# A change to a kernel

A Trainium2 kernel in Tile. Each change is traced through the code before it is run; then its result is given, and at the end why.

## The inputs

From the reference program:

~~~python
D_MODEL = 1024
BATCH = 1
SEQ = 1024
DEPTH = 1
N_META = 16
GRID_W = 64
M_HEADS = 4
M_DV = 256
M_DK = 128
M_INNER = M_HEADS * M_DV
M_CONV = 3
M_CHUNK = 64
NA_HEADS = 8
NA_DH = 64
NA_INNER = NA_HEADS * NA_DH
NA_WIN_H_MAX = 8
NA_WIN_W = 16
NA_SEG_W = NA_WIN_W
NA_REGION_W = 2 * NA_WIN_W
N_BRANCH = 2
D_FF = 4 * D_MODEL
EPS = 1e-6
NEG_LOG_GATE = -1e9
OFF_MX = 0
OFF_MO = OFF_MX + M_INNER
OFF_MG = OFF_MO + M_INNER
OFF_Q = OFF_MG + 4 * M_HEADS
OFF_K = OFF_Q + NA_INNER
OFF_V = OFF_K + NA_INNER
OFF_G = OFF_V + NA_INNER
D_IN_PROJ = OFF_G + N_BRANCH * D_MODEL
kernel_name = "hybrid_mlstm_natten_block"
_first_inputs = setup_inputs
_narrow_inputs = setup_inputs
~~~

The reference program's inputs, by name, type and shape:

~~~text
x: float32 [1, 1024, 1024]
meta_tokens: float32 [16, 1024]
norm1_g: float32 [1024]
w_in: float32 [1024, 5648]
mlstm_conv_w: float32 [3, 1, 1024]
mlstm_conv_b: float32 [1024]
mlstm_wq: float32 [4, 256, 128]
mlstm_wk: float32 [4, 256, 128]
mlstm_gate_b: float32 [4, 4]
mlstm_norm_g: float32 [4, 256]
mlstm_skip: float32 [1024]
na_q_norm_g: float32 [64]
na_k_norm_g: float32 [64]
na_rpb: float32 [8, 15, 31]
na_meta_bias: float32 [8, 16]
w_branch_a: float32 [1024, 1024]
w_branch_b: float32 [512, 1024]
w_out: float32 [1024, 1024]
norm2_g: float32 [1024]
w_ff1: float32 [1024, 4096]
w_ff2: float32 [4096, 1024]
~~~

## The kernel

This version passes the check below. Parts that the changes do not touch are left out, as marked.

~~~python
from collections import deque
from contextlib import ExitStack
import numpy as np
import concourse.bass as bass
import concourse.tile as tile
from concourse import mybir
F32 = mybir.dt.float32
F32R = mybir.dt.float32r
AF = mybir.ActivationFunctionType
OP = mybir.AluOpType
PSUM = bass.MemoryType.PSUM
DRAM = bass.MemoryType.DRAM
D = 1024
S = 1024
NM = 16
L = S + NM
KC = 8
EPS = 1e-6
BIG = 1e30
NB3 = ((0, 256), (256, 384), (640, 400))
NB2 = ((NM, 512), (NM + 512, 512))
REG0 = (0, 8, 24, 32)
NSLOT = 44
FILL = (
# ... lines 25 to 34 left out
GS, GL = 6, 8
KB, FF = 2, 9
D2 = 2
NP_ = 2
AH1, AH2, NE1, NE2, ZH, BULK = 5, 2, 1, 5, 11, 3.0
TCARGS = dict(schedule_with_timeline_sim=True)
C_G1, C_G2, C_CW, C_CB, C_NG, C_SK, C_GQ, C_GK, C_GB, NCOL = 0, 8, 16, 40, 48, 56, 64, 65, 66, 67
K_ID, K_ON, K_CM, NCON = 0, 128, 256, 288
class Filler:
    def __init__(self):
        self.jobs = deque()
        self.done = set()
        self.debt = 0.0
        self.left = 0.0
        self.weight = 0.0
    def add(self, name, gen, cost):
        self.jobs.append((name, gen))
        self.left += cost
    def plan(self, weight):
        self.weight = weight
    def _step(self):
        name, gen = self.jobs[0]
        try:
            c = next(gen)
        except StopIteration:
            self.jobs.popleft()
            self.done.add(name)
            return 0.0
        self.left -= c
        return c
    def fill(self, us):
        self.debt += us
        while self.debt > 0 and self.jobs:
            self.debt -= self._step()
        if not self.jobs:
            self.debt = 0.0
    def share(self, w):
        us = self.left * min(1.0, w / max(self.weight, 1e-9))
        self.weight -= w
        self.fill(us)
    def need(self, name):
        while name not in self.done:
            self._step()
        self.debt = min(self.debt, 0.0)
class Load:
    def __init__(self):
        self.t = {"V": 0.0, "S": 0.0, "G": 0.0, "P": 0.0}
    def add(self, kind, ns):
        if kind == "P":
            self.t["P"] += ns
        else:
            self.t[kind] = max(self.t[kind], self.t["P"]) + ns
    def pick(self, options):
        return min(options, key=lambda o: max(self.t[o[0]], self.t["P"]) + o[1])
class Eng:
    FAST = ("tensor_copy", "tensor_scalar", "memset")
    def __init__(self, eng, kind, load):
        self._e, self._k, self._l = eng, kind, load
    def __getattr__(self, name):
        fn = getattr(self._e, name)
# ... lines 95 to 112 left out
class Weights:
    def __init__(self, nc, slot, raw, ahead, hi, lo):
        self.nc, self.slot, self.raw, self.ahead = nc, slot, raw, ahead
        self.hi, self.lo = hi, lo
        self.srcs = []
        self.raws = {}
        self.parts = {}
        self.n_dma = 0
        self.n_split = 0
    def add(self, src, n):
        self.srcs.append((src, n))
        return len(self.srcs) - 1
    def load_to(self, i):
        while self.n_dma <= min(i, len(self.srcs) - 1):
            src, n = self.srcs[self.n_dma]
            t = self.raw(f"wr{self.n_dma}")
            dst = t[:, 0:n * src.shape[-1]]
            if n > 1:
                dst = dst.rearrange("p (a b) -> p a b", a=n)
            self.nc.sync.dma_start(dst, src)
            self.raws[self.n_dma] = (t, n * src.shape[-1])
            self.n_dma += 1
    def split_to(self, i):
        while self.n_split <= min(i, len(self.srcs) - 1):
            j = self.n_split
            self.load_to(j + self.ahead)
            t, w = self.raws.pop(j)
            h = self.slot(f"wh{j}", F32R)
            l = self.slot(f"wl{j}", F32R)
            self.hi(h[:, 0:w], t[:, 0:w])
            self.lo(l[:, 0:w], t[:, 0:w], h[:, 0:w], 0.5)
            self.parts[j] = (h, l)
            self.n_split += 1
    def get(self, i, ahead=1):
        self.split_to(i + ahead)
        return self.parts.pop(i)
def build(tc, A, taps=None):
    nc = tc.nc
    taps = taps or {}
    load = Load()
    V, SC, GP, PE = (Eng(e, k, load) for e, k in ((nc.vector, "V"), (nc.scalar, "S"), (nc.gpsimd, "G"), (nc.tensor, "P")))
    dma = nc.sync.dma_start
    ctx = ExitStack()
    def tap(name, ap):
        if name in taps:
            dma(taps[name], ap)
    cp = ctx.enter_context(tc.tile_pool(name="const", bufs=1))
    sp = ctx.enter_context(tc.tile_pool(name="slots", bufs=NSLOT))
    psg = ctx.enter_context(tc.tile_pool(name="psg", bufs=2, space=PSUM))
    psx = ctx.enter_context(tc.tile_pool(name="psx", bufs=6, space=PSUM))
    dp = ctx.enter_context(tc.tile_pool(name="scratch", bufs=1, space=DRAM))
    qp = ctx.enter_context(tc.tile_pool(name="tiny", bufs=8))
    def slot(name, dt=F32):
        return sp.tile([128, L], dt, name=name, tag="S")
    def bank(name="x"):
        return psx.tile([128, 512], F32, name=name, tag="x")
    def gbank(name="g"):
        return psg.tile([128, 512], F32, name=name, tag="g")
    def tiny(n=1, name="tn"):
        return qp.tile([128, 8], F32, name=name, tag="tiny")[:, 0:n]
    def free(ap):
        n = 1
        for d in ap.shape[1:]:
            n *= d
        return n
    def copy(out, src, psum=False):
        n = free(out)
        k = load.pick([("V", 65 + n * (1.1 if psum else 0.55)), ("S", 90 + n * 0.85)])[0]
        if k == "V":
            V.tensor_copy(out, src)
        else:
            SC.copy(out, src)
    def either(n, bulk):
        return V if load.pick([("V", 65 + n * 1.15), ("G", (100 + n * 2.3) * bulk)])[0] == "V" else GP
    def rest(out, src, part, bulk=1.0):
        either(free(out), bulk).tensor_sub(out, src, part.bitcast(F32))
    def mm3(out, ah, al, bh, bl, first, last):
        PE.matmul(out, ah, bh, start=first, stop=False)
        PE.matmul(out, ah, bl, start=False, stop=False)
        PE.matmul(out, al, bh, start=False, stop=last)
    cols = cp.tile([128, NCOL], F32, name="cols")
    con = cp.tile([128, NCON], F32, name="con")
# ... lines 195 to 198 left out
    def load_x(t):
        if t == 0:
            dma(xt[0][NM:128, 0:D], A["x"][0:128 - NM, :])
            dma(xt[0][0:NM, 0:D], A["meta"])
        else:
            dma(xt[t][0:rows[t], 0:D], A["x"][t * 128 - NM:t * 128 - NM + rows[t], :])
# ... lines 205 to 211 left out
    ones_r = cp.tile([128, 128], F32R, name="ones_r")
    SC.copy(ones_r, con[:, K_ON:K_ON + 128])
    eps_t = cp.tile([128, 1], F32, name="eps")
    V.memset(eps_t, EPS)
    warm = cp.tile([128, 1], F32, name="warm")
    SC.activation(warm, eps_t, AF.Sqrt)
    def col(i):
        return cols[:, i:i + 1]
    F = Filler()
    W = Weights(nc, slot, slot, 1, copy, rest)
    def wcol(src, c0, kc, width=128):
        return W.add(src[:, c0:c0 + width].rearrange("(k p) c -> p k c", p=128), kc)
    def rstd(out, ss, n, p=128):
        m = ss.shape[-1]
        v = tiny(m, "rv")[0:p]
        a = tiny(m, "ra")[0:p]
        r = tiny(m, "rr")[0:p]
        V.tensor_scalar(v, ss, 1.0 / n, EPS, OP.mult, OP.add)
        SC.activation(a, v, AF.Sqrt)
        V.reciprocal(r, a)
        V.tensor_tensor(a, r, r, OP.mult)
        V.tensor_tensor(a, a, v, OP.mult)
        V.tensor_scalar(a, a, -0.5, 1.5, OP.mult, OP.add)
        V.tensor_tensor(out, r, a, OP.mult)
    w_in = A["w_in"]
    OFF_MO, OFF_MG, OFF_Q, OFF_K, OFF_V, OFF_G = 1024, 2048, 2064, 2576, 3088, 3600
# ... lines 238 to 260 left out
    ss = cp.tile([128, 16], F32, name="ss1")
    rs = cp.tile([128, 16], F32, name="rs1")
    junk = slot("junk")
    def norm1(t):
        p = rows[t]
        x_, s_, r_ = xt[t][0:p, 0:D], ss[0:p, t:t + 1], rs[0:p, t:t + 1]
        SC.activation(junk[0:p, 0:D], x_, AF.Square, accum_out=s_)
        rstd(r_, s_, D, p)
        V.tensor_scalar(x_, x_, r_, None, OP.mult)
    def transpose_group(ts):
        o = slice(ts[0] * 128, ts[-1] * 128 + rows[ts[-1]])
        n = o.stop - o.start
        for k in range(KC):
            pt = bank("pt")
            for t in ts:
                c = t * 128 - o.start
                PE.transpose(pt[:, c:c + rows[t]], xt[t][0:rows[t], k * 128:(k + 1) * 128], ident[0:rows[t], 0:rows[t]])
            g = col(C_G1 + k)
            SC.activation(xh[k][:, o], pt[:, 0:n], AF.Identity, scale=g)
            V.scalar_tensor_tensor(xl[k][:, o], pt[:, 0:n], g, xh[k][:, o].bitcast(F32), OP.mult, OP.subtract)
# ... lines 281 to 292 left out
    for src, dst in ((0, 0), (4, 64), (8, 32), (12, 96)):
        src, dst = slice(src, src + 4), slice(dst, dst + 4)
# ... lines 295 to 297 left out
    def gemm_block(wh, wl, n0, n, ks=KC, act=(xh, xl), off=0):
        ps = gbank()[:, 0:n]
        m = slice(n0 - off, n0 - off + n)
        for k in range(ks):
            c = slice(k * 128, (k + 1) * 128)
            mm3(ps, wh[:, c], wl[:, c], act[0][k][:, m], act[1][k][:, m], k == 0, k == ks - 1)
            yield 3 * n * 0.000422
        return ps
    def gemm_in(wi, blocks, evac, ks=KC, act=(xh, xl), off=0, ahead=1):
        wh, wl = W.get(wi, ahead)
        for b, (n0, n) in enumerate(blocks):
            ps = yield from gemm_block(wh, wl, n0, n, ks, act, off)
            evac(b, n0, n, ps)
    def run(gen):
        while True:
            try:
                next(gen)
            except StopIteration as e:
                return e.value
    xm = {}
    def job_xm(j):
        xm[j] = slot(f"xm{j}")
        yield from gemm_in(w_mx[j], NB3, lambda b, n0, n, ps: copy(xm[j][:, n0:n0 + n], ps, True))
    tmo = {}
    def job_mo(j):
        tmo[j] = slot(f"tmo{j}")
        yield from gemm_in(w_mo[j], NB2, lambda b, n0, n, ps: SC.activation(
            tmo[j][:, n0 - NM:n0 - NM + n], ps, AF.Tanh, scale=0.5))
    msp = ExitStack()
    mp = msp.enter_context(tc.tile_pool(name="m", bufs=2))
    masks = mp.tile([128, 256], F32, name="masks", bufs=1)
    R = 36
# ... lines 330 to 337 left out
        ts = ((2, 3, 4), (5, 6, 7, 8), ())[b]
# ... lines 339 to 349 left out
    tm = mp.tile([128, 8, 4, 2, 4], F32, name="tm", bufs=1)
    kam = mp.tile([NM, 4], F32, name="kam", bufs=1)
    decb = mp.tile([128, 8, 8], F32, name="decb", bufs=1)
    rowd = dp.tile([8, S], F32, name="rowd")
    decd = dp.tile([8, 8], F32, name="decd")
    yad = dp.tile([8, 128, S], F32, name="yad")
    def gate_math():
# ... lines 357 to 359 left out
        ch = lambda t, p=slice(0, R): t[p, NM:L].rearrange("p (c t) -> p c t", t=128)
# ... lines 361 to 379 left out
        sc = mp.tile([R, 4, 8], F32, name="gsc", bufs=1)
# ... lines 381 to 396 left out
        dm = mp.tile([R, 1], F32, name="dm", bufs=1)
# ... lines 398 to 417 left out
    LI, WI, KA, GI = 0, 1, 2, 3
    def conv(u, e):
        j = 2 * u + e
        x_, c_ = xm[j], slot(f"xc{j}")
        SC.activation(c_, x_, AF.Identity, scale=col(C_CW + 8 + j), bias=col(C_CB + j))
        V.scalar_tensor_tensor(c_[:, 1:L], x_[:, 0:L - 1], col(C_CW + j), c_[:, 1:L], OP.mult, OP.add)
        V.scalar_tensor_tensor(c_[:, 0:L - 1], x_[:, 1:L], col(C_CW + 16 + j), c_[:, 0:L - 1], OP.mult, OP.add)
        t_ = slot(f"xt{j}")
        SC.activation(t_, c_, AF.Tanh, scale=0.5)
        V.scalar_tensor_tensor(c_, t_, 1.0, c_, OP.add, OP.mult)
        sx[j] = c_
    def conv_split(u, e):
        j = 2 * u + e
        h_, l_ = slot(f"xch{j}", F32R), slot(f"xcl{j}", F32R)
        copy(h_, sx[j])
        rest(l_, sx[j], h_)
        xcs[u, e] = h_, l_
    va = lambda t: t.rearrange("p (c e) -> p c e", c=4)
    xcs = {}
    def head_a(u, after_conv=lambda: None):
        wr = mp.tile([128, 4, 128], F32, name="wqkr", tag="wqkr", bufs=1)
# ... lines 439 to 447 left out
        wqk = mp.tile([128, 1024], F32R, name="wqk", tag="wqk", bufs=1)
# ... lines 449 to 453 left out
        vm = mp.tile([NM, 2, 260], F32R, name="vmm", tag="vmm", bufs=1)
# ... lines 455 to 495 left out
    def head_b(u, xc, wv, vh, vl, vm, qk_):
        qh, ql, kf = qk_
        kh, kl = slot(f"kh{u}", F32R), slot(f"kl{u}", F32R)
# ... lines 499 to 506 left out
        kt = mp.tile([128, 1024], F32, name="kt", tag="kt", bufs=1)
# ... lines 508 to 515 left out
        kmh = mp.tile([NM, 128], F32R, name="kmh", tag="kmh", bufs=1)
        kml = mp.tile([NM, 128], F32R, name="kml", tag="kml", bufs=1)
# ... lines 518 to 545 left out
        def kw(d, c):
            h_ = mp.tile([128, 128], F32R, name="kwh", tag=f"kwh{d}")
            l_ = mp.tile([128, 128], F32R, name="kwl", tag=f"kwl{d}")
            s = tm[:, c, KA, d, u:u + 1]
            src = kt[:, c * 128:(c + 1) * 128]
            SC.activation(h_, src, AF.Copy, scale=s)
            V.scalar_tensor_tensor(l_, src, s, h_.bitcast(F32), OP.mult, OP.subtract)
            return h_, l_
        def state(d, cprev, ps, c):
            c_ = mp.tile([128, 260], F32, name="C", tag=f"C{d}")
            if cprev is None:
                V.tensor_copy(c_[:, 0:258], ps[:, 0:258])
            else:
                V.scalar_tensor_tensor(c_[:, 0:258], cprev[:, 0:258], decb[:, d * 4 + u, c:c + 1], ps[:, 0:258],
                                       OP.mult, OP.add)
            h_ = mp.tile([128, 260], F32R, name="Ch", tag=f"Ch{d}")
            l_ = mp.tile([128, 260], F32R, name="Cl", tag=f"Cl{d}")
            copy(h_[:, 0:258], c_[:, 0:258])
            rest(l_[:, 0:258], c_[:, 0:258], h_[:, 0:258], 1.0)
            return c_, h_, l_
# ... lines 566 to 569 left out
        C = [state(0, None, pu, 0), None]
        kws = [kw(0, 0), kw(1, 7)]
        seen = [False] * 8
        ssh = mp.tile([128, 8], F32, name="ssh", tag="ssh")
        rsh = mp.tile([128, 8], F32, name="rsh", tag="rsh")
        def finish(cs):
            for c in cs:
                jk = mp.tile([128, 256], F32, name="jk", tag="jk", bufs=1)
                SC.activation(jk, hv[c // 4][:, c % 4], AF.Square, accum_out=ssh[:, c:c + 1])
            for c in (cs[0], cs[2]):
                rstd(rsh[:, c:c + 2], ssh[:, c:c + 2], 256)
            for c in cs:
                V.tensor_scalar(hv[c // 4][:, c % 4], hv[c // 4][:, c % 4], rsh[:, c:c + 1], None, OP.mult)
        def finish2(cs):
            for e in range(2):
                j = 2 * u + e
                pt = bank("pt")
                for i, c in enumerate(cs):
                    PE.transpose(pt[:, i * 128:(i + 1) * 128], hv[c // 4][:, c % 4, e * 128:(e + 1) * 128], ident)
                for i in (0, 2):
                    n0 = cs[i] * 128
                    o = ya[j][:, n0:n0 + 256]
                    V.scalar_tensor_tensor(o, pt[:, i * 128:i * 128 + 256], col(C_NG + j), o, OP.mult, OP.add)
                    V.scalar_tensor_tensor(o, tmo[j][:, n0:n0 + 256], 1.0, o, OP.add, OP.mult)
        for i in range(8):
# ... lines 595 to 619 left out
            for d in range(2):
                n_ = mp.tile([128, 258], F32, name="nn", tag=f"nn{d}")
# ... lines 622 to 664 left out
        def end():
            finish2((0, 1, 6, 7))
            for j in (2 * u, 2 * u + 1):
                dma(yad[j], ya[j])
                tap(f"ya{j}", ya.pop(j))
        return end
    rpbd = dp.tile([4, 16, 8, 480], F32, name="rpbd")
    mbias = cp.tile([128, 8, NM], F32, name="mbias")
# ... lines 673 to 685 left out
    NAT = {}
    def job_na(u):
        qf = slot(f"nqf{u}")
        yield from gemm_in(w_q[u], NB2, lambda b, n0, n, ps: copy(qf[:, n0 - NM:n0 - NM + n], ps, True),
                           ahead=1)
        kf = slot(f"nkf{u}")
        yield from gemm_in(w_k[u], NB3, lambda b, n0, n, ps: copy(kf[:, n0:n0 + n], ps, True),
                           ahead=1)
        NAT[u] = (qf, kf)
    def split_v(ps, out):
        src = ps.rearrange("p (b h c) -> p b h c", h=2, c=64)
        out = out.rearrange("p (b e c) -> p b e c", e=4, c=64)
        hi = out[:, :, 0:4:3, :]
        copy(hi, src, True)
        V.tensor_sub(out[:, :, 1:3, :], src, hi.bitcast(F32))
# ... lines 701 to 719 left out
        SC.activation(sk, sk, AF.Ln, scale=1.0 / 64, bias=eps_t)
        GP.tensor_copy(sq[:, S:L], sk[:, 0:NM])
        SC.activation(sq, sq, AF.Exp, scale=-0.5)
        SC.activation(sk, sk, AF.Exp, scale=-0.5)
        for _ in range(6):
# ... lines 725 to 728 left out
        for h_ in range(2):
# ... lines 730 to 748 left out
    LOC, MET = (NM, 0), (0, 384)
    tiles = [(u, s_, h_) for u in range(4) for s_ in range(4) for h_ in range(2)]
    vreg, smat, pts, vmeta, kreg = {}, {}, {}, {}, {}
    def s0(i):
        u, s_, h_ = tiles[i]
        qs, k2, kl, vf = NAT[u]
        if h_ == 0:
            kreg[u, s_] = NP.tile([128, 2, 544], F32R, name="kreg", tag="kreg", bufs=KB)
# ... lines 757 to 783 left out
    def s1(i):
        P = PT_[i % NP_]
# ... lines 786 to 800 left out
    def s2(i):
        u, s_, h_ = tiles[i]
        vf = NAT[u][-1]
        if i % 8 == 0:
            vt = NP.tile([128, 128], F32, name="vt")
# ... lines 806 to 810 left out
            vm = NP.tile([128, 256], F32R, name="vm", tag="vm", bufs=2)
# ... lines 812 to 814 left out
        if h_ == 0:
# ... lines 816 to 820 left out
            v_ = NP.tile([128, 1024], F32R, name="vreg", tag="vreg", bufs=2)
            split_v(pv, v_)
            vreg[u, s_] = v_
        P = PT_[i % NP_]
# ... lines 825 to 836 left out
    def two(t, c, d):
        return t[:, 0:1024].rearrange("p (b q) -> p b q", q=128)[:, c:c + d + 1:d, :]
    def s3(i):
        u, s_, h_ = tiles[i]
# ... lines 841 to 858 left out
        lo_ = NP.tile([128, 256], F32, name="plo", tag="plo", bufs=2)
# ... lines 860 to 866 left out
    GE = 16 * 0.65
    GX = 24 * 1040 * 0.000422
    gated = dp.tile([8, 128, S], F32, name="gated")
    ga = {}
    def job_gb(j):
        g_ = slot(f"gb{j}")
        yield from gemm_in(w_gb[j], NB2, lambda b, n0, n, ps: SC.activation(
            g_[:, n0 - NM:n0 - NM + n], ps, AF.Tanh, scale=0.5))
        dma(gated[j], g_[:, 0:S])
    def job_ga(j):
        def ev(b, n0, n, ps):
            if j % 2 == 0:
                ga[j // 2, b] = slot(f"ga{j}{b}")
            SC.activation(ga[j // 2, b][:, (j % 2) * 512:(j % 2) * 512 + 512], ps, AF.Tanh, scale=0.5)
        yield from gemm_in(w_ga[j], NB2, ev)
# ... lines 882 to 914 left out
    NP = nsp.enter_context(tc.tile_pool(name="nap", bufs=1))
    KR = NP.tile([128, 2, 544], F32R, name="kr")
    GP.memset(KR[64:128, 0].bitcast(F32), 0.0)
    GP.memset(KR[0:64, 1].bitcast(F32), 0.0)
    BT = [NP.tile([128, 2, 400], F32, name=f"bt{i}") for i in range(2)]
    PT_ = [NP.tile([128, 2, 528], F32, name=f"P{i}") for i in range(NP_)]
# ... lines 921 to 925 left out
    for i in range(n + D2 + 1):
# ... lines 927 to 935 left out
        if i < n:
            s1(i)
        F.share(1)
        if 0 <= i - D2 - 1 < n:
# ... lines 940 to 948 left out
    LP = ctx.enter_context(tc.tile_pool(name="late", bufs=1))
    W.raw = lambda name: LP.tile([128, 1024], F32, name=name, tag="wr", bufs=3)
    W.ahead = 2
    def late(name, dt=F32):
        return LP.tile([128, 1024], dt, name=name, tag="r", bufs=7)
    share_gp = [1.0]
    def lo(e):
        return slice(e * 512, e * 512 + 512)
    def sub(out, a, b):
        either(free(out), share_gp[0]).tensor_sub(out, a, b)
    def add(out, a, b):
        either(free(out), share_gp[0]).tensor_add(out, a, b)
    def hilo(src, name):
        h_, l_ = slot(name + "h", F32R), slot(name + "l", F32R)
        SC.copy(h_[:, 0:S], src[:, 0:S])
        rest(l_[:, 0:S], src[:, 0:S], h_[:, 0:S], share_gp[0])
        return h_, l_
    gbd = dp.tile([4, 2, 128, 1024], F32, name="gbd")
    ybs = []
    for j in range(8):
        if f"ga{j}" not in F.done:
            F.add(f"ga{j}", job_ga(j), GE)
    for u in range(4):
        F.fill(12)
        ybs.append(hilo(yb[u], f"yb{u}"))
    while F.jobs:
        F.fill(12)
    gb = {}
    def load_gb(p):
        for h_ in range(2):
            gb[p, h_] = slot(f"gbq{p}{h_}")
            dma(gb[p, h_][:, 0:1024].rearrange("p (e t) -> p e t", e=2),
                gated[2 * p:2 * p + 2, :, h_ * 512:h_ * 512 + 512].rearrange("e p t -> p e t"))
    def ev_b(j):
        def ev(b, n0, n, ps):
            o = gb[j // 2, b][:, lo(j % 2)]
            V.scalar_tensor_tensor(o, o, 1.0, ps, OP.add, OP.mult)
            if j % 2 == 1:
                dma(gbd[j // 2, b], gb.pop((j // 2, b))[:, 0:1024])
        return ev
    ASIDE = {1: "A11", 2: "A12", 3: "S4", 4: "A22", 5: "S1", 6: "S2", 7: "S3"}
    def s_parts(q, z, name):
        s1 = [slot(f"{name}s1{i}") for i in range(2)]
        for i in range(2):
            add(s1[i][:, 0:S], q[1, i][:, 0:S], q[1, 2 + i][:, 0:S])
            z["S1", i] = hilo(s1[i], f"{name}s1{i}")
        yield
        for i in range(2):
            a11, a21 = q[0, i], q[1, i]
            sub(a21[:, 0:S], a11[:, 0:S], a21[:, 0:S])
            sub(a11[:, 0:S], s1[i][:, 0:S], a11[:, 0:S])
            z["S2", i] = hilo(a11, f"{name}s2{i}")
        yield
        for i in range(2):
            z["S3", i] = hilo(q[1, i], f"{name}s3{i}")
        yield
        for i in range(2):
            z["A22", i] = hilo(q[1, 2 + i], f"{name}a22{i}")
        yield
        for i in range(2):
            sub(q[0, 2 + i][:, 0:S], q[0, 2 + i][:, 0:S], q[0, i][:, 0:S])
            z["S4", i] = hilo(q[0, 2 + i], f"{name}s4{i}")
        yield
    LATE_C = (("w10", 1), ("w10", 2), ("w11", 1))
    class Cols:
        def __init__(self, name, src, z, out, raw_slot):
            self.name, self.src, self.z, self.out, self.raw_slot = name, src, z, out, raw_slot
            self.r, self.c, self.t = {}, {}, {}
            self.gen = self.parts()
        def raw(self, e):
            if e not in self.r:
                n = f"{self.name}r{e}"
                t = slot(n) if self.raw_slot else LP.tile([128, 1024], F32, name=n, tag="wr", bufs=3)
                dma(t[:, 0:1024].rearrange("p (k c) -> p k c", k=8),
                    self.src[:, e * 128:e * 128 + 128].rearrange("(k p) c -> p k c", p=128))
                self.r[e] = t
            return self.r[e]
        def part(self, i, src):
            c = late("c", F32R) if (self.name, i) in LATE_C else slot(f"{self.name}c{i}", F32R)
            SC.copy(c[:, 0:512], src)
            rest(c[:, 512:1024], src, c[:, 0:512], share_gp[0])
            self.c[i] = c
        def parts(self):
            e = self.raw(0)
            b11, b21 = e[:, 0:512], e[:, 512:1024]
            self.part(1, b11)
            yield
            self.part(2, b21)
            yield
            o = self.raw(1)
            b12, b22 = o[:, 0:512], o[:, 512:1024]
            tt = late("tt")
            t1, t2 = tt[:, 0:512], tt[:, 512:1024]
            sub(t1, b12, b11)
            sub(t2, b22, t1)
            self.part(6, t2)
            yield
            sub(b12, b22, b12)
            self.part(7, b12)
            yield
            self.part(5, t1)
            yield
            sub(b21, b21, t2)
            self.part(4, b21)
            yield
            self.part(3, b22)
            self.r = None
            yield
        def prep(self, i, q):
            while i not in self.c:
                next(self.gen)
        def spare(self):
            if "sp" not in self.t:
                self.t["sp"] = late("sp")
            return self.t["sp"]
        def mul(self, i, q):
            ps = gbank("pf") if i in (1,2) else bank("pf")
            c = self.c.pop(i)
            for k in range(4):
                h_, l_ = self.z[ASIDE[i], k // 2]
                m = lo(k % 2)
                mm3(ps, c[:, k * 128:(k + 1) * 128], c[:, 512 + k * 128:512 + (k + 1) * 128], h_[:, m], l_[:, m],
                    k == 0, k == 3)
            t = self.t
            if i == 1:
                pu = late("pu")
                t["p1"], t["u2"] = pu[:, 0:512], pu[:, 512:1024]
                SC.copy(t["p1"], ps)
# ... lines 1077 to 1088 left out
            else:
                self.out(0, 1, ps, t["u2"])
    class Rows:
        def __init__(self, name, quarters, out):
            self.name, self.quarters, self.out = name, quarters, out
            self.q, self.z, self.w = {}, {}, {}
            self.gen = {}
        def load(self, q):
            if q not in self.q:
                self.q[q] = self.quarters(q)
        def part(self, q, i, a, b):
            self.z[q, i] = hilo(a, f"{self.name}z{q}{i}")
            self.w[q, i] = hilo(b, f"{self.name}w{q}{i}")
        def parts(self, q):
            self.load(q)
            c = slice(0, 1024)
            (a11, a12, a21, a22), (b11, b12, b21, b22) = [[t[:, c] for t in x] for x in self.q[q]]
            self.q[q] = None
            self.part(q, 1, a11, b11)
            yield
            self.part(q, 2, a12, b21)
            yield
            s1, t1 = late("s1")[:, c], late("t1")[:, c]
            add(s1, a21, a22)
            sub(t1, b12, b11)
            sub(a21, a11, a21)
            sub(a11, s1, a11)
            sub(a12, a12, a11)
            sub(b11, b22, t1)
            sub(b12, b22, b12)
            sub(b21, b21, b11)
            for i, a, b in ((6, a11, b11), (7, a21, b12), (5, s1, t1), (4, a22, b21), (3, a12, b22)):
                self.part(q, i, a, b)
                yield
        def prep(self, i, q):
            if q not in self.gen:
                self.gen[q] = self.parts(q)
            while (q, i) not in self.z:
                next(self.gen[q])
        def mul(self, i, q):
            if q == 0:
                self.ps = [bank("pf") for _ in range(4)]
            z, w = self.z.pop((q, i)), self.w.pop((q, i))
            for t in range(4):
                for a in range(2):
                    m = slice(a * 512 + t * 128, a * 512 + t * 128 + 128)
                    mm3(self.ps[t], z[0][:, m], z[1][:, m], w[0][:, lo(a)], w[1][:, lo(a)],
                        q == 0 and a == 0, q == 1 and a == 1)
            if q == 1:
                for t in range(4):
                    self.out(i, t, self.ps[t])
    seq, before, after, ready = [], {}, {}, {}
    done = 0
    def ensure(n, now):
        nonlocal done
        while done <= min(n, len(seq) - 1) and ready.get(done, 0) <= now:
            o, i, q = seq[done]
            o.prep(i, q)
            done += 1
    za = {}
    yq = {}
    def load_ya(h_):
        for i in range(4):
            yq[h_, i] = slot(f"yq{h_}{i}")
            dma(yq[h_, i][:, 0:1024].rearrange("p (e t) -> p e t", e=2),
                yad[2 * i:2 * i + 2, :, h_ * 512:h_ * 512 + 512].rearrange("e p t -> p e t"))
    def out_a(p):
        def out(h_, e, ps, addend):
            g, b = ga[p, h_][:, lo(e)], gb[p, h_][:, lo(e)]
            c = cols_a[p].spare()[:, 512:1024]
            V.tensor_add(c, ps, addend)
            V.scalar_tensor_tensor(g, g, 1.0, c, OP.add, OP.mult)
            V.scalar_tensor_tensor(g, b, 2.0, g, OP.mult, OP.add)
        return out
    cols_a = [Cols(f"wa{p}", A["w_a"][:, p * 256:p * 256 + 256], za, out_a(p), False) for p in range(4)]
    sy = s_parts(yq, za, "y")
    NBS = ((0, 512), (512, 512))
    load_gb(0)
    for j in range(8):
        if j == 7:
            cols_a[0].prep(2, 0)
        if j % 2 == 0 and j < 6:
            load_gb(j // 2 + 1)
# ... lines 1172 to 1174 left out
        if j in (3, 4):
            for i in (0, 1):
                za["A11" if j == 3 else "A12", i] = hilo(yq[0, 2 * (j - 3) + i], f"ya{j}{i}")
        if j >= 5:
            next(sy)
    ybs = None
    for _ in sy:
        pass
    zs = {}
    zf = {}
    zz = {}
    hx = []
    oa = {}
    h2d = dp.tile([S, D], F32, name="h2d")
    def norm2(t):
        zs[t] = late("jk2") if t % 4 < 2 else slot("jk2")
        SC.activation(zs[t][:, 0:D], hx[t][:, 0:D], AF.Square, accum_out=ss[:, t:t + 1])
        rstd(rs[:, t:t + 1], ss[:, t:t + 1], D)
        V.tensor_scalar(zs[t][:, 0:D], hx[t][:, 0:D], rs[:, t:t + 1], None, OP.mult)
    def zt(h_, ks):
        for k in ks:
            pt = bank("pt")
            for i in range(4):
                PE.transpose(pt[:, i * 128:(i + 1) * 128], zs[h_ * 4 + i][:, k * 128:(k + 1) * 128], ident)
            if k % 2 == 0:
                zf[h_, k // 2] = slot(f"zf{h_}{k}")
            o = zf[h_, k // 2][:, lo(k % 2)]
            if load.pick([("V", 65 + 512 * 1.1), ("S", 90 + 512 * 0.85)])[0] == "V":
                V.tensor_scalar(o, pt, col(C_G2 + k), None, OP.mult)
            else:
                SC.activation(o, pt, AF.Copy, scale=col(C_G2 + k))
    def out_quarters(q):
        a = [ga[p, h_] for p, h_ in ((q, 0), (2 + q, 0), (q, 1), (2 + q, 1))]
        b = []
        for kh in range(2):
            for ch in range(2):
                t = slot(f"wo{q}{kh}{ch}")
                r0 = kh * 512 + q * 256
                dma(t[:, 0:1024].rearrange("p (a c) -> p a c", a=2),
                    A["w_out"][r0:r0 + 256, ch * 512:ch * 512 + 512].rearrange("(a p) c -> p a c", p=128))
                b.append(t)
        return a, b
    def load_x2(t):
        x_ = slot(f"hx{t}")
        dma(x_[:, 0:D], A["x"][t * 128:(t + 1) * 128, :])
        hx.append(x_)
    def out_o(i, t, ps):
        if t == 0 and i in (1, 6):
            oa[i] = [slot(f"oa{i}{n}") for n in range(2)]
        x = lambda j: oa[j][t // 2][:, lo(t % 2)]
        h11, h12 = hx[t][:, 0:512], hx[t][:, 512:1024]
        if i in (5, 7, 4):
            h21, h22 = hx[4 + t][:, 0:512], hx[4 + t][:, 512:1024]
        def acc(o, a):
            V.scalar_tensor_tensor(o, ps, 0.25, a, OP.mult, OP.add)
        if i == 1:
            SC.activation(x(1), ps, AF.Copy, scale=0.25)
            acc(h11, h11)
        elif i == 2:
            acc(h11, h11)
        elif i == 6:
            acc(x(6), x(1))
            add(h12, h12, x(6))
        elif i == 5:
            acc(h12, h12)
            acc(h22, h22)
        elif i == 3:
            acc(h12, h12)
            finish_h(t)
        elif i == 7:
            acc(x(6), x(6))
            add(h21, h21, x(6))
            add(h22, h22, x(6))
        else:
            acc(h21, h21)
            finish_h(4 + t)
    def finish_h(t):
        dma(h2d[t * 128:(t + 1) * 128, :], hx[t][:, 0:D])
        norm2(t)
    out_p = Rows("po", out_quarters, out_o)
    z2d = dp.tile([16, 2, 128, 1024], F32, name="z2d")
    def out_1(p):
        zq, cnt = {}, [0, 0]
        def out(h_, e, ps, addend):
            if h_ not in zq:
                zq[h_] = slot(f"zq{p}{h_}")
            o = zq[h_][:, lo(e)]
            V.tensor_add(o, ps, addend)
            V.scalar_tensor_tensor(o, o, 0.0, o, OP.max, OP.mult)
            cnt[h_] += 1
            if cnt[h_] == 2:
                dma(z2d[p, h_], zq.pop(h_)[:, 0:1024])
        return out
    cols_1 = [Cols(f"w1{p}", A["w_ff1"][:, p * 256:p * 256 + 256], zz, out_1(p), p < 3) for p in range(16)]
    acc, HQ = {}, {2: (0, 0), 3: (0, 1), 4: (1, 0), 5: (1, 1)}
    NG = 4
    def quarters2(g):
        def get(q):
            a, b = [], []
            c = 2 * g + q
            for h_ in range(2):
                for kh in range(2):
                    t = slot(f"zr{c}{kh}{h_}")
                    dma(t[:, 0:1024], z2d[2 * c + kh, h_])
                    a.append(t)
            for kh in range(2):
                for ch in range(2):
                    t = slot(f"w2r{c}{kh}{ch}")
                    r0 = (4 * c + 2 * kh) * 128
                    dma(t[:, 0:1024].rearrange("p (a c) -> p a c", a=2),
                        A["w_ff2"][r0:r0 + 256, ch * 512:ch * 512 + 512].rearrange("(a p) c -> p a c", p=128))
                    b.append(t)
            return a, b
        return get
    def load_h2(name, i):
        h_, ch = HQ[i]
        ts = []
        for n in range(2):
            t = slot(f"{name}{n}")
            r0 = h_ * 512 + n * 256
            dma(t[:, 0:1024].rearrange("p (a c) -> p a c", a=2),
                h2d[r0:r0 + 256, ch * 512:ch * 512 + 512].rearrange("(a p) c -> p a c", p=128))
            ts.append(t)
        return ts
    def out_2(g):
        def out(i, t, ps):
            if g == 0 and t == 0:
                acc[i] = load_h2(f"acc{i}", i) if i in (2, 3, 4) else [slot(f"acc{i}{n}") for n in range(2)]
            if g == NG - 1 and i == 1 and t == 0:
                acc["h"] = load_h2("hq", 5)
            x = lambda j: acc[j][t // 2][:, lo(t % 2)]
            if g == 0 and i not in (2, 3, 4):
                SC.copy(x(i), ps)
            else:
                V.tensor_add(x(i), x(i), ps)
            if g < NG - 1:
                return
            if i == 2:
                add(x(2), x(2), x(1))
            elif i == 6:
                add(x(6), x(6), x(1))
            elif i == 7:
                add(x(7), x(7), x(6))
                add(x(4), x(4), x(7))
            elif i == 5:
                add(x(3), x(3), x(6))
                add(x(3), x(3), x(5))
                add(x(5), x(5), x(7))
                add(x(5), x(5), x("h"))
            if i in HQ:
                h_, ch = HQ[i]
                r0 = h_ * 512 + t * 128
                dma(A["out"][r0:r0 + 128, ch * 512:ch * 512 + 512], x(i))
        return out
    rows_2 = [Rows(f"f{g}", quarters2(g), out_2(g)) for g in range(NG)]
    def group(objs, early):
        for o in objs[:early]:
            seq.extend([(o, 1, 0), (o, 2, 0)])
        for o in objs[:early]:
            seq.extend([(o, i, 0) for i in (6, 7, 5)+(3,4)])
        for o in objs[early:]:
            seq.extend([(o, i, 0) for i in (1, 6, 2, 7, 5)+(3,4)])
    def hook(d, n, fn):
        d.setdefault(n, []).append(fn)
    group(cols_a, NE1)
    n_o = len(seq)
    seq += [(out_p, i, q) for i in (1, 2, 6, 5, 3, 7, 4) for q in range(2)]
    n_1 = len(seq)
    group(cols_1, NE2)
    n_2 = len(seq)
    seq += [(o, i, q) for o in rows_2 for i in (1, 2, 6, 7, 5, 4, 3) for q in range(2)]
    for p in range(4):
        n = next(k for k, x in enumerate(seq) if x[0] is cols_a[p])
        hook(before, max(n - 3, 0), lambda p=p: load_gba(p))
        hook(before, n, lambda p=p: (cols_a[p].raw(0), cols_a[p].raw(1)))
    def load_gba(p):
        for h_ in range(2):
            gb[p, h_] = slot(f"gba{p}{h_}")
            dma(gb[p, h_][:, 0:1024], gbd[p, h_])
    for k in range(n_o, n_o + 14):
        ready[k] = n_o - 0 if k < n_o + 3 else n_o
    for t in range(4):
        hook(before, n_o - 7 + t, lambda t=t: load_x2(t))
        hook(before, n_o + 2 + t, lambda t=t: load_x2(t + 4))
    ready[n_1] = n_o + 11
    def z_half(k0):
        zt(0, range(k0, k0 + 4))
        for i in range(2):
            zz["A11" if k0 == 0 else "A12", i] = hilo(zf[0, k0 // 2 + i], f"za{k0}{i}")
    hook(before, n_o + ZH, lambda: z_half(0))
    hook(before, n_o + ZH + 1, lambda: z_half(4))
    for p in range(NE2):
        hook(before, n_o + 9 + p, lambda p=p: cols_1[p].raw(0))
    hook(before, n_1 - 0, lambda: ensure(n_1 + 2 * NE2 - 1, n_1))
    hook(before, n_1, lambda: zt(1, range(8)))
    sz = s_parts(zf, zz, "z")
    for k in range(NE2):
        hook(before, n_1 + 2 * k + 3, lambda: next(sz))
    for p in range(16):
        n = next(k for k, x in enumerate(seq) if x[0] is cols_1[p] and x[1] == (6 if p < NE2 else 1))
        hook(before, n - 7 if p >= NE2 else max(n - 5, n_1 + 2 * NE2), lambda p=p: (cols_1[p].raw(0), cols_1[p].raw(1)))
    for g in range(1, NG):
        for q in range(2):
            hook(before, n_2 + 14 * g - 5 + 3 * q, lambda g=g, q=q: rows_2[g].load(q))
    for n, (o, i, q) in enumerate(seq):
        for fn in before.get(n, ()):
            fn()
        share_gp[0] = BULK if n >= n_1 + 2 * NE2 + 14 else 1.5 if n<n_o else 1.5 if n<n_1 else 1.0
        ah = AH2 if n >= n_2 or n_o <= n < n_1 - 6 else AH1
        if n_1 <= n < n_1 + 2 * NE2:
            ah = n_1 + 2 * NE2 - 1 - n
        ensure(n + ah, n)
        o.mul(i, q)
    ctx.close()
def layout(inp):
    f = lambda n: np.ascontiguousarray(np.asarray(inp[n]))
    out = {}
    out["x"] = f("x").reshape(S, D)
    out["meta"] = f("meta_tokens")
    out["w_in"] = f("w_in")
    out["w_a"] = f("w_branch_a")
    out["w_b"] = f("w_branch_b")
    out["w_out"] = f("w_out")
    out["w_ff1"] = f("w_ff1")
    out["w_ff2"] = f("w_ff2")
    out["wq"] = f("mlstm_wq")
    out["wk"] = f("mlstm_wk")
    out["mbias"] = f("na_meta_bias")
    cols = np.zeros((128, NCOL), np.float32)
    pk = lambda a: a.reshape(-1, 128).T
    cols[:, C_G1:C_G1 + 8] = pk(f("norm1_g"))
    cols[:, C_G2:C_G2 + 8] = pk(f("norm2_g"))
    cols[:, C_CW:C_CW + 24] = pk(f("mlstm_conv_w").reshape(3 * 1024))
    cols[:, C_CB:C_CB + 8] = pk(f("mlstm_conv_b"))
    cols[:, C_NG:C_NG + 8] = pk(f("mlstm_norm_g").reshape(1024))
    cols[:, C_SK:C_SK + 8] = pk(f("mlstm_skip"))
    cols[:, C_GQ] = np.tile(f("na_q_norm_g"), 2)
    cols[:, C_GK] = np.tile(f("na_k_norm_g"), 2)
    gb = f("mlstm_gate_b")
    for i, p in enumerate((0, 64, 32, 96)):
        cols[p:p + 4, C_GB] = gb[i]
    out["cols"] = cols
    con = np.zeros((128, NCON), np.float32)
    con[:, K_ID:K_ID + 128] = np.eye(128, dtype=np.float32)
    con[0:64, K_ON:K_ON + 64] = 1.0
    con[64:128, K_ON + 64:K_ON + 128] = 1.0
# ... lines 1421 to 1433 left out
def kernel(**inputs):
    import concourse.bacc as bacc
    from concourse.bass_utils import run_bass_kernel_spmd
    arrays = layout(inputs)
    nc = bacc.Bacc("TRN2", target_bir_lowering=False, num_devices=1, dynamic_dma_scratch_size=1024)
    aps = {n: nc.dram_tensor(n, a.shape, mybir.dt.from_np(a.dtype), kind="ExternalInput").ap()
           for n, a in arrays.items()}
    aps["out"] = nc.dram_tensor("out", (S, D), F32, kind="ExternalOutput").ap()
    with tile.TileContext(nc, **TCARGS) as tc:
        build(tc, aps)
    r = run_bass_kernel_spmd(nc, [arrays], core_ids=[0])
    return np.asarray(r.results[0]["out"]).reshape(1, S, D)
~~~

## The check

Each version is built for the chip and then run in the instruction-level simulator with its race detector on. The run must end, and the outputs must be finite and agree with the reference within bounds. A version can fail by a data race, a semaphore race, a deadlock, NaN or inf, wrong values, a read of memory that it has not written, or a refusal by the build. The simulator fills memory that was never written with NaN and refuses most reads of bytes that still belong to an earlier tile. Tile gives a tile its slot at its first write; tiles of one tag take their slots in the order in which the code first writes them, while other ready work may be reordered; a deadlock over slots is found when the kernel is built.

## Change 1, to the kernel above

~~~diff
--- before.py
+++ after.py
@@ -36,7 +36,7 @@
 KB, FF = 2, 9
 D2 = 2
 NP_ = 2
-AH1, AH2, NE1, NE2, ZH, BULK = 5, 2, 1, 5, 11, 3.0
+AH1, AH2, AH3, NE1, NE2, NT2, ZH, BULK = 5, 2, 4, 1, 5, 2, 11, 3.0
 TCARGS = dict(schedule_with_timeline_sim=True)
 C_G1, C_G2, C_CW, C_CB, C_NG, C_SK, C_GQ, C_GK, C_GB, NCOL = 0, 8, 16, 40, 48, 56, 64, 65, 66, 67
 K_ID, K_ON, K_CM, NCON = 0, 128, 256, 288
@@ -951,6 +951,8 @@
     W.ahead = 2
     def late(name, dt=F32):
         return LP.tile([128, 1024], dt, name=name, tag="r", bufs=7)
+    def raw_late(name):
+        return LP.tile([128, 1024], F32, name=name, tag="wr", bufs=3)
     share_gp = [1.0]
     def lo(e):
         return slice(e * 512, e * 512 + 512)
@@ -1019,8 +1021,7 @@
             if e not in self.r:
                 n = f"{self.name}r{e}"
                 t = slot(n) if self.raw_slot else LP.tile([128, 1024], F32, name=n, tag="wr", bufs=3)
-                dma(t[:, 0:1024].rearrange("p (k c) -> p k c", k=8),
-                    self.src[:, e * 128:e * 128 + 128].rearrange("(k p) c -> p k c", p=128))
+                dma(t[:, 0:1024], self.src[e])
                 self.r[e] = t
             return self.r[e]
         def part(self, i, src):
@@ -1089,26 +1090,35 @@
             else:
                 self.out(0, 1, ps, t["u2"])
     class Rows:
-        def __init__(self, name, quarters, out):
-            self.name, self.quarters, self.out = name, quarters, out
+        def __init__(self, name, quarters, out, tmp):
+            self.name, self.quarters, self.out, self.tmp = name, quarters, out, tmp
             self.q, self.z, self.w = {}, {}, {}
             self.gen = {}
         def load(self, q):
             if q not in self.q:
                 self.q[q] = self.quarters(q)
-        def part(self, q, i, a, b):
-            self.z[q, i] = hilo(a, f"{self.name}z{q}{i}")
-            self.w[q, i] = hilo(b, f"{self.name}w{q}{i}")
+        def part(self, q, i, a, b, da=None, db=None):
+            self.z[q, i] = self.split(a, da, f"{self.name}z{q}{i}")
+            self.w[q, i] = self.split(b, db, f"{self.name}w{q}{i}")
+        def split(self, t, src, name):
+            if src is None:
+                return hilo(t, name)
+            h_, l_ = slot(name + "h", F32R), slot(name + "l", F32R)
+            SC.copy(h_[:, 0:S], t)
+            SC.activation(l_[:, 0:S], h_[:, 0:S].bitcast(F32), AF.Copy, scale=-1.0)
+            nc.gpsimd.dma_start(l_[:, 0:S], src, accum_op=OP.add)
+            return h_, l_
         def parts(self, q):
             self.load(q)
             c = slice(0, 1024)
-            (a11, a12, a21, a22), (b11, b12, b21, b22) = [[t[:, c] for t in x] for x in self.q[q]]
+            (a11, a12, a21, a22), (b11, b12, b21, b22) = [[t[:, c] for t, _ in x] for x in self.q[q]]
+            (_, _, _, d22), (_, _, e21, e22) = [[src for _, src in x] for x in self.q[q]]
             self.q[q] = None
             self.part(q, 1, a11, b11)
             yield
-            self.part(q, 2, a12, b21)
+            self.part(q, 2, a12, b21, None, e21)
             yield
-            s1, t1 = late("s1")[:, c], late("t1")[:, c]
+            s1, t1 = self.tmp("s1")[:, c], self.tmp("t1")[:, c]
             add(s1, a21, a22)
             sub(t1, b12, b11)
             sub(a21, a11, a21)
@@ -1117,8 +1127,10 @@
             sub(b11, b22, t1)
             sub(b12, b22, b12)
             sub(b21, b21, b11)
-            for i, a, b in ((6, a11, b11), (7, a21, b12), (5, s1, t1), (4, a22, b21), (3, a12, b22)):
-                self.part(q, i, a, b)
+            n = None
+            for i, a, b, da, db in ((6, a11, b11, n, n), (7, a21, b12, n, n), (5, s1, t1, n, n), (4, a22, b21, d22, n),
+                                    (3, a12, b22, n, e22)):
+                self.part(q, i, a, b, da, db)
                 yield
         def prep(self, i, q):
             if q not in self.gen:
@@ -1160,7 +1172,7 @@
             V.scalar_tensor_tensor(g, g, 1.0, c, OP.add, OP.mult)
             V.scalar_tensor_tensor(g, b, 2.0, g, OP.mult, OP.add)
         return out
-    cols_a = [Cols(f"wa{p}", A["w_a"][:, p * 256:p * 256 + 256], za, out_a(p), False) for p in range(4)]
+    cols_a = [Cols(f"wa{p}", A["w_a"][2 * p:2 * p + 2], za, out_a(p), False) for p in range(4)]
     sy = s_parts(yq, za, "y")
     NBS = ((0, 512), (512, 512))
     load_gb(0)
@@ -1204,15 +1216,13 @@
             else:
                 SC.activation(o, pt, AF.Copy, scale=col(C_G2 + k))
     def out_quarters(q):
-        a = [ga[p, h_] for p, h_ in ((q, 0), (2 + q, 0), (q, 1), (2 + q, 1))]
+        a = [(ga[p, h_], None) for p, h_ in ((q, 0), (2 + q, 0), (q, 1), (2 + q, 1))]
         b = []
         for kh in range(2):
             for ch in range(2):
                 t = slot(f"wo{q}{kh}{ch}")
-                r0 = kh * 512 + q * 256
-                dma(t[:, 0:1024].rearrange("p (a c) -> p a c", a=2),
-                    A["w_out"][r0:r0 + 256, ch * 512:ch * 512 + 512].rearrange("(a p) c -> p a c", p=128))
-                b.append(t)
+                dma(t[:, 0:1024], A["w_out"][kh * 2 + q, ch])
+                b.append((t, None))
         return a, b
     def load_x2(t):
         x_ = slot(f"hx{t}")
@@ -1251,7 +1261,7 @@
     def finish_h(t):
         dma(h2d[t * 128:(t + 1) * 128, :], hx[t][:, 0:D])
         norm2(t)
-    out_p = Rows("po", out_quarters, out_o)
+    out_p = Rows("po", out_quarters, out_o, late)
     z2d = dp.tile([16, 2, 128, 1024], F32, name="z2d")
     def out_1(p):
         zq, cnt = {}, [0, 0]
@@ -1265,7 +1275,7 @@
             if cnt[h_] == 2:
                 dma(z2d[p, h_], zq.pop(h_)[:, 0:1024])
         return out
-    cols_1 = [Cols(f"w1{p}", A["w_ff1"][:, p * 256:p * 256 + 256], zz, out_1(p), p < 3) for p in range(16)]
+    cols_1 = [Cols(f"w1{p}", A["w_ff1"][2 * p:2 * p + 2], zz, out_1(p), p < 3 or p == 15) for p in range(16)]
     acc, HQ = {}, {2: (0, 0), 3: (0, 1), 4: (1, 0), 5: (1, 1)}
     NG = 4
     def quarters2(g):
@@ -1275,33 +1285,33 @@
             for h_ in range(2):
                 for kh in range(2):
                     t = slot(f"zr{c}{kh}{h_}")
-                    dma(t[:, 0:1024], z2d[2 * c + kh, h_])
-                    a.append(t)
+                    src = z2d[2 * c + kh, h_]
+                    dma(t[:, 0:1024], src)
+                    a.append((t, src))
             for kh in range(2):
                 for ch in range(2):
                     t = slot(f"w2r{c}{kh}{ch}")
-                    r0 = (4 * c + 2 * kh) * 128
-                    dma(t[:, 0:1024].rearrange("p (a c) -> p a c", a=2),
-                        A["w_ff2"][r0:r0 + 256, ch * 512:ch * 512 + 512].rearrange("(a p) c -> p a c", p=128))
-                    b.append(t)
+                    src = A["w_ff2"][2 * c + kh, ch]
+                    dma(t[:, 0:1024], src)
+                    b.append((t, src))
             return a, b
         return get
-    def load_h2(name, i):
+    def load_h2(ts, i):
         h_, ch = HQ[i]
-        ts = []
-        for n in range(2):
-            t = slot(f"{name}{n}")
+        for n, t in enumerate(ts):
             r0 = h_ * 512 + n * 256
             dma(t[:, 0:1024].rearrange("p (a c) -> p a c", a=2),
                 h2d[r0:r0 + 256, ch * 512:ch * 512 + 512].rearrange("(a p) c -> p a c", p=128))
-            ts.append(t)
         return ts
     def out_2(g):
         def out(i, t, ps):
             if g == 0 and t == 0:
-                acc[i] = load_h2(f"acc{i}", i) if i in (2, 3, 4) else [slot(f"acc{i}{n}") for n in range(2)]
+                new = {2: (slot, slot), 3: (slot, slot), 4: (raw_late, raw_late), 5: (late, raw_late)}.get(i, (late, late))
+                acc[i] = [fn(f"acc{i}{n}") for n, fn in enumerate(new)]
+                if i in (2, 3, 4):
+                    load_h2(acc[i], i)
             if g == NG - 1 and i == 1 and t == 0:
-                acc["h"] = load_h2("hq", 5)
+                acc["h"] = load_h2([slot(f"hq{n}") for n in range(2)], 5)
             x = lambda j: acc[j][t // 2][:, lo(t % 2)]
             if g == 0 and i not in (2, 3, 4):
                 SC.copy(x(i), ps)
@@ -1326,7 +1336,7 @@
                 r0 = h_ * 512 + t * 128
                 dma(A["out"][r0:r0 + 128, ch * 512:ch * 512 + 512], x(i))
         return out
-    rows_2 = [Rows(f"f{g}", quarters2(g), out_2(g)) for g in range(NG)]
+    rows_2 = [Rows(f"f{g}", quarters2(g), out_2(g), slot) for g in range(NG)]
     def group(objs, early):
         for o in objs[:early]:
             seq.extend([(o, 1, 0), (o, 2, 0)])
@@ -1340,7 +1350,8 @@
     n_o = len(seq)
     seq += [(out_p, i, q) for i in (1, 2, 6, 5, 3, 7, 4) for q in range(2)]
     n_1 = len(seq)
-    group(cols_1, NE2)
+    group(cols_1[:-NT2], NE2)
+    seq += [(o, i, 0) for i in (1, 6, 2, 7, 5, 3, 4) for o in cols_1[-NT2:]]
     n_2 = len(seq)
     seq += [(o, i, q) for o in rows_2 for i in (1, 2, 6, 7, 5, 4, 3) for q in range(2)]
     for p in range(4):
@@ -1375,12 +1386,14 @@
         hook(before, n - 7 if p >= NE2 else max(n - 5, n_1 + 2 * NE2), lambda p=p: (cols_1[p].raw(0), cols_1[p].raw(1)))
     for g in range(1, NG):
         for q in range(2):
-            hook(before, n_2 + 14 * g - 5 + 3 * q, lambda g=g, q=q: rows_2[g].load(q))
+            hook(before, n_2 + 14 * g - 7 + 3 * q, lambda g=g, q=q: rows_2[g].load(q))
+    for q in range(2):
+        hook(before, n_2 - 10 + 5 * q, lambda q=q: rows_2[0].load(q))
     for n, (o, i, q) in enumerate(seq):
         for fn in before.get(n, ()):
             fn()
-        share_gp[0] = BULK if n >= n_1 + 2 * NE2 + 14 else 1.5 if n<n_o else 1.5 if n<n_1 else 1.0
-        ah = AH2 if n >= n_2 or n_o <= n < n_1 - 6 else AH1
+        share_gp[0] = 1e6 if n >= n_2 - 8 else BULK if n >= n_1 + 2 * NE2 + 14 else 1.5 if n < n_1 else 1.0
+        ah = AH3 if n >= n_2 else AH2 if n_o <= n < n_1 - 6 else AH1
         if n_1 <= n < n_1 + 2 * NE2:
             ah = n_1 + 2 * NE2 - 1 - n
         ensure(n + ah, n)
@@ -1392,11 +1405,15 @@
     out["x"] = f("x").reshape(S, D)
     out["meta"] = f("meta_tokens")
     out["w_in"] = f("w_in")
-    out["w_a"] = f("w_branch_a")
+    blk = lambda w, n: np.ascontiguousarray(
+        w.reshape(w.shape[0] // 128, 128, -1, n).transpose(2, 1, 0, 3)).reshape(-1, 128, w.shape[0] // 128 * n)
+    qtr = lambda w: np.ascontiguousarray(
+        w.reshape(-1, 2, 128, 2, 512).transpose(0, 3, 2, 1, 4)).reshape(-1, 2, 128, 1024)
+    out["w_a"] = blk(f("w_branch_a"), 128)
     out["w_b"] = f("w_branch_b")
-    out["w_out"] = f("w_out")
-    out["w_ff1"] = f("w_ff1")
-    out["w_ff2"] = f("w_ff2")
+    out["w_out"] = qtr(f("w_out"))
+    out["w_ff1"] = blk(f("w_ff1"), 128)
+    out["w_ff2"] = qtr(f("w_ff2"))
     out["wq"] = f("mlstm_wq")
     out["wk"] = f("mlstm_wk")
     out["mbias"] = f("na_meta_bias")
~~~

### Trace

1. The hunks, in order.
- Constants: `AH3` = 4, `NT2` = 2.
- `raw_late`: tag "wr" of `LP`, bufs 3.
- `Cols.raw`: loads `self.src[e]`, [128, 1024].
- `Rows`: takes `tmp`; new `split`, where ScalarE writes −h into `l_` (F32R) and a GpSimd DMA adds `src`; used for `e21`, `d22`, `e22`; `s1`, `t1` come from `tmp`.
- `cols_a`, `out_quarters`, `cols_1`, `quarters2`: new DRAM indices, quarters as pairs; `p == 15` takes raws from tag "S".
- `load_h2`, `out_2`: accumulators spread over tags "S", "r", "wr".
- `rows_2`: `tmp` = `slot`.
- `seq`: `cols_1[14]` and `cols_1[15]` interleaved.
- Hooks: earlier loads, two new ones for `rows_2[0]`; `share_gp`, `ah`.
- `layout`: `blk`, `qtr`.

2. Do the layouts hold the same bytes? `blk` reshapes (1024, N) to (k, p, block, c) and transposes to (block, p, k, c). Entry 2p+e is columns p·256+e·128 as "p (k c)", the old pattern; `w_ff1` has 32 blocks, and p = 15 reads 30 and 31. `qtr` splits rows as (r, a, p) and columns as (ch, c), giving (r, ch, p, a·512+c). For `w_out` the old r0 = kh·512+q·256 gives r = 2kh+q; for `w_ff2` r0 = (4c+2kh)·128 gives r = 2c+kh, at most 15 of 16. All four match. `add_weights` is left out.

3. Is the new low part right? `l_` must be t − h. The sum is −h + `src`, so t must still equal `src` when `SC.copy(h_, t)` runs.
- `b21`: part 2 precedes `sub(b21, b21, b11)`. In part 4 the altered `b21` goes with `db` = None.
- `a22`: only read, by `add(s1, a21, a22)`. It is the fourth of `a` (h_ = 1, kh = 1), and `d22` is the fourth source.
- `b22`: only read; `e21` and `e22` are the third and fourth of `b`.
- `out_p` passes None everywhere and uses `hilo`.
The values agree with `rest`.

4. Is `nc.gpsimd.dma_start(l_[:, 0:S], src, accum_op=OP.add)` legal? The source is F32 in DRAM, the destination F32R in SBUF, both [128, 1024]. The Trainium skill, "DMA: Bandwidth & Descriptors", states that a float32r destination always casts, and that both cast and accumulate belong to the GpSimd queue, which is the queue used. Each element is named once, and a row of 1024 elements is under the 2048 limit of the adding unit. Whether cast and accumulate may be joined in one DMA, the Trainium skill does not say. This stays open.

5. Descriptor space. `dynamic_dma_scratch_size=1024` is unchanged, and no printed line of the passing kernel issues a GpSimd DMA. The Trainium skill, "Debugging Trainium Hangs", warns of overflow of the Pool carveout. This DMA has 128 contiguous rows of 4096 bytes, 8 rows per engine, the simplest shape. The capacity of a 1024-byte scratch cannot be formed from the printed lines, so this is a second open risk.

6. Ordering of the accumulate. It reads and later writes `l_`; any other write in between would be lost. The accesses are `SC.activation` (write), the DMA, and `mm3` (read), all on one pool tile, so Tile puts a wait on each edge. `l_[:, 0:S]` is fully written before the DMA reads it. `d22` is `z2d[2c+1, 1]`, a `dp` tile written once by `dma(z2d[p, h_], ...)`; for c = 7 that store is traced by n_2−1 and the read near n_2+48. `share_gp` = 1e6 from n_2−8 only moves `add`/`sub` to VectorE.

7. Earlier loads. `rows_2[0].load(0)` at n_2−10 reads `z2d[0..1]`, `load(1)` at n_2−5 reads `z2d[2..3]`; g = 3 loads at n_2+35 and n_2+38. All stores come earlier in the trace, and `load` is guarded by `if q not in self.q`.

8. Tag "r", 7 slots. `cols_1[13]` runs n_2−21 to n_2−15. `tt` of 14 is written at n_2−17 and `tt` of 15 at n_2−16, beside `pu` and `sp` of 13: 4 live. Later `tt`, `pu`, `sp` for two objects: at most 4 at once. Part of `mul` is left out. From n_2+1 the accumulators take 2 each for i = 1, 6, 7 and 1 for i = 5: 7, held to the end. `rows_2` uses `slot` for `s1`, `t1`, so no eighth tile is asked for. It fits exactly.

9. Tag "wr", 3 slots. The raws of 14 are hooked at n_2−21, before that trip's `ensure`; the second waits for a raw of 13. `ensure(n_2−16)` preps (13, 3), which runs the generator through parts 4 and 3 and needs no "wr" tile, so the release comes. Object 15 uses "S". Then `acc[5][1]` at n_2+9 and `acc[4]` at n_2+11 make 3, with no later request.

10. Tag "S", 44 slots. `zz` holds 7·2·2 = 28; the interleave frees 4 after each pair.
- n_2−20: 28 + 6 `c` + 2 raws = 36.
- n_2−10: 20 + 6 + 2 + 8 + 1 = 37.
- n_2−5: 12 + 5 + 16 + 4 `zq` + 4 parts = 41.
- n_2−3: 8 + 3 + 16 + 3 + 12 = 42.
- n_2−1 (`ah` = 5, up to n_2+4): 4 + 1 + 16 + 20 + 2 (`s1`, `t1`) + `zq`. `out(0, 1, ...)` and the pop at `cnt == 2` leave about one `zq`: 44. An excess would only wait, since the pending stores and `mul` free slots without taking parts.
- Middle group, local trip 10: 16 parts + 16 raws + 4 acc + 4 = 40; next local 0: 20 + 16 + 4 + 2 = 42; local 1: 20 + 14 + 4 + 4 = 42, then `a11`, `b11` of q = 1 free 2.
- Last group: `hq` adds 2 to 40, giving 42.
No count passes 44.

11. PSUM. `gbank` (2 slots) serves i = 1 for 14 and 15 in a row; each is drained by `SC.copy(t["p1"], ps)`. i = 2 follows after two `bank` trips. No new tile shape or pool is added, so SBUF totals stand.

12. Accumulator contents. For i in (2, 3, 4) `load_h2` fills columns 0:1024 before `V.tensor_add`; the others get `SC.copy(x(i), ps)` per half for t = 0..3. [128, 1024] tiles cover `lo(0)` and `lo(1)`. Nothing unwritten is read.

13. Weighing. Layouts, values, orderings and the three slot counts close on printed lines, tightly but without a cycle. The riskiest new access is the accumulating GpSimd DMA into `l_`; `SC.activation(l_[:, 0:S], h_..., scale=-1.0)` writes its destination first, and its queue is the one that allows cast and accumulate. The remaining dangers, neither shown by the code, are a refusal of that DMA over the float32r destination or the small scratch, then a slot deadlock at n_2−1. The version is expected to pass.

Verdict before the run: it passes the check (chance of passing: 57 in 100).

### Result

The version passed the check. It also gave the right result on a Trainium2 chip.

## Why change 1 passed

A near version deadlocked:

~~~text
DeadlockException: Deadlock detected!
Tile w115r1_12846 (needed by I-12847, InstDMACopy from kernel.py::1024) is waiting for a slot of tag 'wr' of pool 'late' (bufs=3); all of that tag's slots are held by w114r0_12818, w114r1_12820, w115r0_12844.
Tile pf_13038 (needed by I-13039, InstMatmult from kernel.py::111) is waiting for a slot of tag 'g' of pool 'psg' (bufs=2); all of that tag's slots are held by pf_12966, pf_12985.
If the tiles on a line above must be live at the same time, raise bufs= for their tag or give some of them another tag.
  line 1459, in kernel: with tile.TileContext(nc, **TCARGS) as tc:
~~~

From that version to this one:

~~~diff
--- before.py
+++ after.py
@@ -37,5 +37,5 @@
 D2 = 2
 NP_ = 2
-AH1, AH2, AH3, NE1, NE2, NT2, ZH, BULK = 5, 2, 2, 1, 5, 2, 11, 3.0
+AH1, AH2, AH3, NE1, NE2, NT2, ZH, BULK = 5, 2, 4, 1, 5, 2, 11, 3.0
 TCARGS = dict(schedule_with_timeline_sim=True)
 C_G1, C_G2, C_CW, C_CB, C_NG, C_SK, C_GQ, C_GK, C_GB, NCOL = 0, 8, 16, 40, 48, 56, 64, 65, 66, 67
@@ -1276,5 +1276,5 @@
                 dma(z2d[p, h_], zq.pop(h_)[:, 0:1024])
         return out
-    cols_1 = [Cols(f"w1{p}", A["w_ff1"][2 * p:2 * p + 2], zz, out_1(p), p < 3) for p in range(16)]
+    cols_1 = [Cols(f"w1{p}", A["w_ff1"][2 * p:2 * p + 2], zz, out_1(p), p < 3 or p == 15) for p in range(16)]
     acc, HQ = {}, {2: (0, 0), 3: (0, 1), 4: (1, 0), 5: (1, 1)}
     NG = 4
@@ -1389,5 +1389,5 @@
             hook(before, n_2 + 14 * g - 7 + 3 * q, lambda g=g, q=q: rows_2[g].load(q))
     for q in range(2):
-        hook(before, n_2 - 4 + 3 * q, lambda q=q: rows_2[0].load(q))
+        hook(before, n_2 - 10 + 5 * q, lambda q=q: rows_2[0].load(q))
     for n, (o, i, q) in enumerate(seq):
         for fn in before.get(n, ()):
~~~

The tightest place is tag "wr" of pool "late" (`bufs=3`) under the new interleave `for i in (1, 6, 2, 7, 5, 3, 4) for o in cols_1[-NT2:]`. The raws of object 14 are hooked at n_2−21 and those of 15 at n_2−20. In `Cols.parts`, r0 lives until `self.part(4, b21)` and r1 until `self.part(3, b22)`. For object 14 both are traced at n_2−9, but part 6 of object 15, traced at n_2−16, already needs its r1. Four raws are therefore live at once.

`p < 3 or p == 15` moves two of them to tag "S". With `p < 3`, the message shows `w115r1_12846` waiting while `w114r0_12818`, `w114r1_12820` and `w115r0_12844` hold "wr". The check's rule that tiles of one tag are first written in code order closes the cycle: c4 and c3 of object 14 queue in "S" behind c6 of 15, which needs the missing raw.

The wait of `pf_13038` on tag "g" likely follows from this. `pu`, which drains the i = 1 banks, queues in "r" behind `tt` of 15.

The original kernel has `p < 3` too. There the later objects run one after another, so object p finishes its parts on the trip that requests the raws of p+1.

The trace in hindsight. The forecast was right. Step 9 decided it by placing object 15's raws in "S", without showing that four raws overlap. Step 13 ranked the accumulating DMA first and put the slot danger at n_2−1 in "S"; the near run broke on "wr". Step 6's "read near n_2+48" is exactly n_2+49, since entry (4, 1) of g = 3 is n_2+53 and `ah` is 4. One statement of step 6 is false: `share_gp` = 1e6 does not only move `add`/`sub`, since `hilo` and `Cols.part` pass `share_gp[0]` to `rest`, whose low-part subtractions move to VectorE as well; this changes the engine, not the values. The chip result settles steps 4 and 5: cast plus accumulate into float32r worked here with the 1024 scratch. The `sp` count in step 8 and the `zq` counts in step 10 rested on left-out lines of `mul`.

To carry over. When a change interleaves objects that used to run one after another, recount each small pool tag they share from first write to last read, with the lookahead applied. Check that the instruction freeing a slot does not queue, in another tag's write order, behind the tile that waits.
